# A change to a kernel

A Trainium2 kernel in raw Bass. Each change is traced through the code before it is run; then its result is given, and at the end why.

## The inputs

From the reference program:

~~~python
D_MODEL = 1024
BATCH = 1
SEQ = 256
DEPTH = 2
HEAD_DIM = 64
D_MIX = D_MODEL
RWKV_HEADS = (3 * D_MIX) // (8 * HEAD_DIM)
D_RWKV = RWKV_HEADS * HEAD_DIM
ATTN_HEADS = (3 * D_MIX) // (8 * HEAD_DIM)
D_ATTN = ATTN_HEADS * HEAD_DIM
D_CONV = D_MIX - D_RWKV - D_ATTN
DECAY_LORA = 32
ICLR_LORA = 32
GATE_LORA = 64
CONV_WIDTH = 31
DILATED_PATTERNS = ((128, 1), (512, 4), (2048, 16))
ATTN_BLOCK = 128
D_FF = 2816
NORM_EPS = 1e-6
RWKV_GN_EPS = 64e-5
CONV_LN_EPS = 1e-5
D_SHIFT = 3 * D_RWKV + DECAY_LORA + ICLR_LORA + GATE_LORA
D_IN = D_SHIFT + 3 * D_ATTN + 2 * D_CONV
DEPTH_2 = 1
D_MIX_2 = D_MODEL
ATTN_WIDTH = D_MIX_2 // 2
CONV_WIDTH_2 = D_MIX_2 // 4
POOL_WIDTH = D_MIX_2 - ATTN_WIDTH - CONV_WIDTH_2
N_ATTN_HEADS = ATTN_WIDTH // HEAD_DIM
POOL_WINDOWS = (2, 4, 8, 16)
N_POOL_GROUPS = len(POOL_WINDOWS)
POOL_GROUP = POOL_WIDTH // N_POOL_GROUPS
CONV_K = 3
MOBA_BLOCK = 256
MOBA_TOP_K = 3
NUM_BUCKETS = 32
MAX_DISTANCE = 1024
LN_EPS = 1e-5
NEG_INF = -1e30
def setup_inputs(seed=0):
    out = dict(first_inputs(seed))
    for name, value in second_inputs(seed + 1).items():
        if name != "x":
            out[name + "_2"] = value
    return out
def setup_inputs(seed=0):
    import zlib
    import numpy as np
    out = dict(_drawn_inputs(seed))
    spreads = {}
    factors = {'rwkv_w2': 4.036,
     'rwkv_k_k': 3.358,
     'rwkv_ln_b': 7.518,
     'attn_q_norm': 5.203,
     'attn_k_norm': 5.025,
     'conv_dw_b': 3.351,
     'conv_ln_b': 7.426,
     'ln1_g_2': 2.835}
    for name, (base, spread) in spreads.items():
        noise = np.random.default_rng([zlib.crc32(name.encode()), seed]).standard_normal(out[name].shape)
        drawn = base * np.exp(spread * noise) if base else spread * noise
        out[name] = __import__('jax').numpy.asarray(drawn.astype(out[name].dtype))
    for name, factor in factors.items():
        out[name] = (out[name] * factor).astype(out[name].dtype)
    return out
~~~

## The kernel

This version passes the check below. Parts that the changes do not touch are left out, as marked.

~~~python
from contextlib import ExitStack
import numpy as np
import concourse.bass as bass
from concourse import mybir
F32 = mybir.dt.float32
F32R = mybir.dt.float32r
ALU = mybir.AluOpType
ACT = mybir.ActivationFunctionType
AX = mybir.AxisListType.X
P = 128
SEQ, D, DEPTH = 256, 1024, 2
NT = SEQ // P
# ... lines 13 to 19 left out
NH1, NH2 = 6, 8
# ... lines 21 to 33 left out
assert GROUPS == 11 and NCH == 23 and DEPTH == 2
R, K, V, LORA, AQ, AK, AV, CU, CG = 0, 3, 6, 9, 10, 13, 16, 19, 21
# ... lines 36 to 40 left out
    rows, at = {}, 0
# ... lines 42 to 50 left out
def constants():
# ... lines 52 to 59 left out
    parts = {
# ... lines 61 to 70 left out
        "scan": np.broadcast_to(f(np.arange(SEQ) % CHUNK != 0), (P, SEQ)),
# ... lines 72 to 79 left out
    parts["poolw"] = np.concatenate(
        [np.concatenate([np.broadcast_to(1.0 / np.minimum(pos, w), (64, SEQ)) for w in pair], 0)
         for pair in ((2, 4), (8, 16))], 1)
    at, cols = 0, {}
# ... lines 84 to 92 left out
    hot = np.zeros((33, 384), np.float32)
    hot[bucket, np.arange(384)] = (d >= 0)
    hot[32] = np.where(d < 0, NEG, 0.0)
    heads = f(np.arange(12 * 64)[None, :] // 64 == np.arange(12)[:, None])
    return packed, cols, hot, heads
# ... lines 98 to 122 left out
SIGNALS = {
    "gain_picked": 1, "gain_psum": 1, "gain_ready": 1, "rows_picked": 1, "params_psum": 1, "params_ready": 1,
    "mu_ready": 1, "half_done": 9, "squares_done": 12, "half_mean": 6, "rms_root": 6, "normed": 6, "turned": 12,
    "h_high": 48, "h_low": 48, "prod_done": 22, "ff_high": 22, "mix_high": 4, "mix_low": 4, "gu_mm": 44,
    "low_copied": 88, "summed": 88, "silu_done": 22, "ff_ready": 22, "x_updated": 12, "proj_ready": 0,
# ... lines 128 to 130 left out
    "bonus_mm": 1, "bonus_ready": 1, "qk_sq": 1, "qk_sum": 1, "qk_root": 1, "qk_inv": 1, "k_rows": 1, "k_spread": 1,
    "k_ready": 1, "tok_mm": 10, "tok_copied": 8, "v_centred": 2, "a_mm": 2, "d_ready": 2, "mats_mm": 6,
    "mats_ready": 6, "dt_ready": 3, "inv_seed": 1, "copy_mm": 27, "add_mm": 15, "copy_done": 27, "add_done": 15,
    "pav_mm": 2, "pav_done": 2, "mat_mm": 2, "mat_done": 2, "sa_mm": 4, "sa_done": 4, "st_mm": 3, "st_done": 3,
    "cend_ready": 3, "y_mm": 2, "y_sq": 2, "y_gated": 2, "gn_var": 2, "gn_root": 2, "gn_rows": 2, "gn_spread": 2,
    "mixr_ready": 2, "score_mm": 6, "biased": 6, "maxed": 6, "exp_done": 12, "p_ready": 6, "pt_mm": 6, "pt_done": 6,
    "av_mm": 6, "mixa_ready": 3, "conv_sig": 1, "conv_acc": 1, "cl_mean": 1, "cl_sq": 1, "cl_var": 1, "cl_root": 1,
    "cl_ready": 1, "mixc_ready": 2, "pool_ready": 0, "pool_mm": 0, "taps_act": 0, "taps_picked": 0, "lag_done": 0,
    "taps_done": 0, "stats_ready": 0,
}
def build(nc, a, out):
    packed_cols = constants()[1]
    ctx = ExitStack()
    with ctx:
        def sb(name, shape):
            return ctx.enter_context(nc.sbuf_tensor(name, shape, F32))
        loaded = {n: ctx.enter_context(nc.semaphore(f"loaded_{n}")) for n in SLOTS}
        high = {n: ctx.enter_context(nc.semaphore(f"high_{n}")) for n in SLOTS}
        split = {n: ctx.enter_context(nc.semaphore(f"split_{n}")) for n in SLOTS}
        used = {n: ctx.enter_context(nc.semaphore(f"used_{n}")) for n in KINDS}
# ... lines 151 to 156 stand in the diff
        tab_in = ctx.enter_context(nc.semaphore("tab_in"))
        tab_ones = ctx.enter_context(nc.semaphore("tab_ones"))
        tab_psum = ctx.enter_context(nc.semaphore("tab_psum"))
        tab_turned = ctx.enter_context(nc.semaphore("tab_turned"))
        biasrow_mm = ctx.enter_context(nc.semaphore("biasrow_mm"))
        spread_ready = ctx.enter_context(nc.semaphore("spread_ready"))
        gain_in = ctx.enter_context(nc.semaphore("gain_in"))
        setup_done = ctx.enter_context(nc.semaphore("setup_done"))
        spread_out = ctx.enter_context(nc.semaphore("spread_out"))
        bias_in = ctx.enter_context(nc.semaphore("bias_in"))
        lora_in = ctx.enter_context(nc.semaphore("lora_in"))
        slot_free = ctx.enter_context(nc.semaphore("slot_free"))
        stored = ctx.enter_context(nc.semaphore("stored"))
        names = """gain_picked gain_psum gain_ready rows_picked params_psum params_ready mu_ready half_done squares_done
            half_mean rms_root normed turned h_high h_low prod_done ff_high mix_high mix_low gu_mm low_copied summed
            silu_done ff_ready x_updated proj_ready dve_link pool_link scaled shifted copied lora_acts lora_mm decay_sig
            iclr_sig gate_copied cum_ready exps_done kk_sq kk_sum kk_root kk_inv kk_rows kk_spread kk_ready rw_ready bonus_sq
            bonus_mm bonus_ready qk_sq qk_sum qk_root qk_inv k_rows k_spread k_ready tok_mm tok_copied v_centred
            a_mm d_ready mats_mm mats_ready dt_ready inv_seed copy_mm add_mm copy_done add_done
# ... lines 176 to 179 left out
        S = {n: ctx.enter_context(nc.semaphore(n)) for n in names}
        past = dict.fromkeys(names, 0)
# ... lines 182 to 188 left out
        cst = sb("cst", [P, list(packed_cols.values())[-1][1]])
        rows = sb("rows", [P, DEPTH, P])
# ... lines 191 to 194 left out
        hot = sb("hot", [33, 384])
# ... lines 196 to 198 left out
        hpair = ctx.enter_context(nc.sbuf_tensor("hT", [P, 2, KC, SEQ], F32R))
# ... lines 200 to 203 left out
        staged = {n: [over_work(f"{n}_{part}", 4096 * i + 2048 * j, 2048) for j, part in enumerate(("hi", "lo"))]
                  for i, n in enumerate(KINDS)}
        ffT = [over_work(f"ff_{part}", 12288 + 1024 * j, 2, 512) for j, part in enumerate(("hi", "lo"))]
        psum = [ctx.enter_context(nc.psum_tensor(f"bank{i}", [P, 512], F32)) for i in range(8)]
# ... lines 208 to 217 left out
        def const(name, parts=slice(0, P)):
            lo, hi = packed_cols[name]
            return cst[parts, lo:hi]
# ... lines 221 to 277 left out
        bias2, o = area(12288, NH2, 2 * P)
        spread = hot[0:NH2, :]
        rows2, o = area(o_ffn + 3072, 2, P)
        tab, o = area(o, 64)
        assert o <= o_ffn + 3584
        wpool, o = area(20184, 2, P)
        assert o <= WORK
        avtok2, o = area(4096, NT, 512)
        logit2, o = area(o, 2, 384)
        probT2, o = area(o, 2, 384)
        cz, o = area(o, 2, SEQ)
        pl, o = area(o, 2, 2, SEQ)
        assert o <= 8192
        rstd = small[:, 0:8]
        eps = {n: small[:, 8 + i:9 + i] for i, n in enumerate(("norm", "gn", "ln", "kk"))}
        amax, anmax, asum, arec = (small[:, 12 + 16 * i:28 + 16 * i].rearrange("p (h t) -> p h t", t=NT)
                                   for i in range(4))
        unused = small[:, 92:93]
        halfsum = small[:, 74:76]
        lnbias = small[:, 93:95]
        lnstat = small[:, 76:88].rearrange("p (a b) -> p a b", a=2)
# ... lines 299 to 308 stand in the diff
        class Chain:
            def __init__(self, eng, sem):
                self.eng, self.sem, self.n = eng, sem, 0
            def __call__(self, ins):
                self.n += 1
                ins.then_inc(self.sem, 1)
                self.eng.wait_ge(self.sem, self.n)
        class Uses:
            def __init__(self, layer):
                self.layer = layer
                self.base = lambda n: sum(FILLS[m][n] for m in range(layer))
                self.n = dict.fromkeys(SLOTS + KINDS, 0)
            def now(self, name, more=0):
                return self.base(name) + (more + self.n[name] + 1)
            def ffn(self, kind):
                for n in SLOTS:
                    self.n[n] += 6 if n.endswith("0") else 5
                for n in KINDS:
                    self.n[n] += ffn_fills(kind)[n]
            def tiles(self):
# ... lines 329 to 340 left out
        for layer in range(DEPTH):
            count = {n: 2 * (6 if n.endswith("0") else 5) for n in SLOTS}
            count |= {n: sum(ffn_fills(last_kind(layer, f))[n] for f in range(2)) for n in KINDS}
# ... lines 344 to 347 left out
        def act_high(act, uses, sl, more=0, more_kind=0, kind=None, cols=2048):
# ... lines 349 to 352 left out
        def dve_low(dve, uses, sl, more=0, kind=None, cols=2048):
# ... lines 354 to 357 left out
        def tile_ready(pe, uses, sl, more=0):
            pe.wait_ge(split[sl], uses.now(sl, more) + 1)
        def products_done(eng, uses, kind, more=0):
# ... lines 361 to 366 left out
        def fill(sp, uses, name, src, more=0):
            n = uses.now(name, more)
            sp.wait_ge(split[name], n)
            sp.sem_inc(slot_free, 1)
            width = src.shape[2]
            dst = slot[name][:, 0:src.shape[1] * width].rearrange("p (c n) -> p c n", n=width)
            sp.dma_start(dst, src).then_inc(loaded[name], 16)
# ... lines 374 to 377 left out
        def sp_ffn(sp, uses, l, wg, g0, wu, u0, wd, last="gate"):
            def gu(g, par_, more=0):
                fill(sp, uses, f"gate{par_}", columns(wg, l, g * 256 + g0), more)
                fill(sp, uses, f"up{par_}", columns(wu, l, g * 256 + u0), more)
            def dn(g, par_, more=0):
                fill(sp, uses, f"down{par_}", krows(wd, l, g * 256), more)
# ... lines 384 to 386 left out
            with sp.Fori(0, LOOPS) as it:
# ... lines 388 to 395 left out
        def sp_proj(sp, uses, l, w, per, starts):
            with sp.Fori(0, 2) as it:
                for j in range(per):
                    fill(sp, uses, PROJ_SLOTS[j], columns(w, l, starts(it, j) * P), it)
            uses.each(PROJ_SLOTS[:per], 2)
        def sp_mix(sp, uses, l, w):
            for n in range(TILES):
                fill(sp, uses, TILE_SLOTS[n], columns(w, l, STARTS[n] * P, P if n == LAST else 256), slots_before(n))
            uses.tiles()
        def sp_out(sp, uses, l, w, slots, pairs_):
            for sl, pair in zip(slots, pairs_):
                fill(sp, uses, sl, krows(w, l, pair * 256))
# ... lines 408 to 411 left out
        def over_groups(eng, body):
            body(0, 0, 0)
            body(1, 1, 0)
            with eng.Fori(0, LOOPS) as it:
                body(it * 2 + 2, 0, it + 1)
                body(it * 2 + 3, 1, it + 1)
            body(10, 0, LOOPS + 1)
        def later(g):
            return not isinstance(g, int) or g >= 2
        def first_group(g, b):
            return isinstance(g, int) and g + b + past["summed"] == 0
        def final(g):
            return isinstance(g, int) and g == GROUPS - 1
        def pe_ffn(pe, uses, f, n_norm, last="gate", gained=True, halves=True):
            b = f * GROUPS
            def wide(g, par_, more=0):
                for q, name in enumerate(("gate", "up")):
                    tile_ready(pe, uses, f"{name}{par_}", more)
                    w = [t_[:, :].rearrange("p (c n) -> p c n", n=256) for t_ in staged[name]]
# ... lines 431 to 436 stand in the diff
                                h_ready(pe, n_norm, c, gained)
                            at = slice(j * P, (j + 1) * P)
                            pe.matmul(bank[:, :], w[0][:, c, at], hpair[:, :, c, :], start=c == 0, stop=False)
                            mm = pe.matmul(bank[:, 0:SEQ], w[1][:, c, at], hT[0][:, c, :], start=False,
                                           stop=c == KC - 1)
                        if j == 0:
                            mm.then_inc(S["gu_mm"], 1)
                    mm.then_inc(used[name], 1)
            def gu(g, par_, more=0):
                if halves:
                    return wide(g, par_, more)
                if later(g):
                    pe.wait_ge(S["ff_ready"], g + (b - 1) + past["ff_ready"])
                for name, bank in (("gate", psum[par_]), ("up", psum[2 + par_])):
                    tile_ready(pe, uses, f"{name}{par_}", more)
                    w = [t_[:, :].rearrange("p (c n) -> p c n", n=256) for t_ in staged[name]]
                    for j in range(2):
                        for c in range(KC):
                            if isinstance(g, int) and g == 0 and name == "gate" and j == 0:
# ... lines 456 to 459 left out
            def down(g, par_, more=0, first=False, final_=False):
# ... lines 461 to 464 left out
                def part(j, t, h):
                    at = slice(j * SEQ + t * P, j * SEQ + (t + 1) * P)
# ... lines 467 to 469 left out
                if final_:
                    for t, h in HALVES:
                        part(0, t, h)
                        mm = part(1, t, h)
                        if (t, h) != HALVES[-1]:
                            mm.then_inc(S["half_done"], 1)
                else:
                    for j in range(2):
                        for t, h in HALVES:
                            mm = part(j, t, h)
# ... lines 480 to 492 left out
        def act_ahead(act, uses, slots=("gate0", "up0")):
            for sl in slots:
                act_high(act, uses, sl)
        def dve_ahead(dve, uses, slots=("gate0", "up0")):
            for sl in slots:
                dve_low(dve, uses, sl)
        def act_ffn(act, uses, f, last):
# ... lines 500 to 502 left out
                    act.wait_ge(S["gu_mm"], g * 2 + (2 * b + q + 1) + past["gu_mm"])
                else:
                    products_done(act, uses, ("gate", "up")[q], g)
                if not first_group(g, b):
                    act.wait_ge(S["summed"], g * 4 + (4 * b + 2 * q + j - 3) + past["summed"])
                act.activation(low[:, q, j * SEQ:(j + 1) * SEQ], psum[2 * q + j][:, SEQ:], ACT.Copy)\
                   .then_inc(S["low_copied"], 1)
            def group(g, par_, more):
                low_half(g, 0, 0)
                low_half(g, 0, 1)
                if not final(g):
                    act_high(act, uses, f"gate{1 - par_}", more + par_, g + 1)
                low_half(g, 1, 0)
                low_half(g, 1, 1)
                act.wait_ge(S["summed"], g * 4 + (4 * b + 2) + past["summed"])
                if later(g):
                    act.wait_ge(S["ff_ready"], g + (b - 1) + past["ff_ready"])
                act.activation(silu[:, par_, :], whole[:, 0, :], ACT.Silu).then_inc(S["silu_done"], 1)
                if not final(g):
                    act_high(act, uses, f"up{1 - par_}", more + par_, g + 1)
# ... lines 523 to 528 stand in the diff
            if later(g) or g + b + past["ff_ready"]:
                dve.wait_ge(S["ff_ready"], g + b + past["ff_ready"])
            dve.tensor_tensor(prod, silu[:, par_, :], up, ALU.mult).then_inc(S["prod_done"], 1)
            dve.wait_ge(S["prod_done"], g + (b + 1) + past["prod_done"])
            if later(g):
                products_done(dve, uses, "down", g - 2)
            dve.tensor_copy(ffT[0][:, par_, :], prod).then_inc(S["ff_high"], 1)
            dve.wait_ge(S["ff_high"], g + (b + 1) + past["ff_high"])
            dve.tensor_tensor(ffT[1][:, par_, :], prod, ffT[0][:, par_, :].bitcast(F32),
                              ALU.subtract).then_inc(S["ff_ready"], 1)
        def dve_ffn(dve, uses, f, last):
            b = f * GROUPS
            def sum_half(g, q, j):
                dve.wait_ge(S["low_copied"], g * 4 + (4 * b + 2 * q + j + 1) + past["low_copied"])
                at = slice(j * SEQ, (j + 1) * SEQ)
                dve.tensor_tensor(whole[:, q, at], psum[2 * q + j][:, 0:SEQ], low[:, q, at], ALU.add)\
                   .then_inc(S["summed"], 1)
            def group(g, par_, more):
                if not first_group(g, b):
                    dve.wait_ge(S["silu_done"], g + b + past["silu_done"])
                sum_half(g, 0, 0)
                sum_half(g, 0, 1)
                if not final(g):
                    dve_low(dve, uses, f"gate{1 - par_}", more + par_)
                sum_half(g, 1, 0)
                sum_half(g, 1, 1)
                dve.wait_ge(S["summed"], g * 4 + (4 * b + 4) + past["summed"])
                dve.wait_ge(S["silu_done"], g + (b + 1) + past["silu_done"])
                dve_hidden(dve, whole[:, 1, :], par_, g, b, uses)
                if not final(g):
                    dve_low(dve, uses, f"up{1 - par_}", more + par_)
                dve_low(dve, uses, f"down{par_}", more, last if final(g) else "down")
            over_groups(dve, group)
            uses.ffn(last)
        def dve_residual(dve, uses, scale, kind, n, halves=HALVES):
            for t, h in halves:
                if (t, h) != HALVES[-1]:
                    dve.wait_ge(S["half_done"], 3 * n + 2 * t + h + 1 + past["half_done"])
                else:
                    products_done(dve, uses, kind, -1)
                xs = x[:, t, h * 512:(h + 1) * 512]
                dve.scalar_tensor_tensor(xs, psum[4 + 2 * t + h][:, :], scale, xs, ALU.mult, ALU.add)\
# ... lines 571 to 580 stand in the diff
                act.wait_ge(S["squares_done"], 4 * n + 2 * t + h + 1 + past["squares_done"])
                if h == 0:
                    act.activation(halfsum[:, t:t + 1], rstd[:, 2 * t:2 * t + 1], ACT.Identity, bias=eps["norm"],
                                   scale=1.0 / D).then_inc(S["half_mean"], 1)
                else:
                    act.wait_ge(S["half_mean"], NT * n + t + 1 + past["half_mean"])
                    act.activation(rstd[:, 4 + t:5 + t], rstd[:, 2 * t + 1:2 * t + 2], ACT.Sqrt,
                                   bias=halfsum[:, t:t + 1], scale=1.0 / D).then_inc(S["rms_root"], 1)
        def dve_norm(dve, n, t, link):
            dve.wait_ge(S["rms_root"], NT * n + t + 1 + past["rms_root"])
            link(dve.reciprocal(rstd[:, 6 + t:7 + t], rstd[:, 4 + t:5 + t]))
            dve.tensor_scalar(hN[:, t, :], x[:, t, :], rstd[:, 6 + t:7 + t], None, ALU.mult)\
               .then_inc(S["normed"], 1)
        def pe_turn(pe, n, src, ready, count=None):
            for t in range(NT):
                if ready == "x_updated":
                    pe.wait_ge(S["x_updated"], 4 * (n - 1) + 2 * t + 2 + past["x_updated"])
                else:
                    pe.wait_ge(S[ready], NT * (n if count is None else count) + t + 1 + past[ready])
                for c in range(KC):
# ... lines 601 to 625 left out
        def pe_proj(pe, uses, per, n_norm, gained=True):
# ... lines 627 to 662 left out
        def pe_out(pe, uses, k, ready, slots, pairs_, steps=range(2)):
# ... lines 664 to 667 left out
            def part(j, t, h):
# ... lines 669 to 672 left out
            if k == 3:
                for t, h in HALVES:
                    part(0, t, h)
                    mm = part(1, t, h)
                    if (t, h) != HALVES[-1]:
                        mm.then_inc(S["half_done"], 1)
            else:
                for j in steps:
                    for t, h in HALVES:
                        mm = part(j, t, h)
# ... lines 683 to 689 left out
        def half(h):
            return slice(64 * (h % 2), 64 * (h % 2) + 64)
# ... lines 692 to 771 left out
        def chunk(k):
            return slice(CHUNK * k, CHUNK * (k + 1))
        def head(h):
            return slice(64 * h, 64 * h + 64)
        def bank_pair(c):
            return c // 2, slice((c % 2) * SEQ, (c % 2 + 1) * SEQ)
        def three(first):
            return [(psum[first][:, :].rearrange("p (a b) -> p a b", a=2), slice(0, 2)),
                    (psum[first + 1][:, 0:SEQ].rearrange("p (a b) -> p a b", a=1), slice(2, 3))]
# ... lines 781 to 801 left out
        def over_heads(inv, n):
            return inv.unsqueeze(2).broadcast_to([P, n, 64])
        def by_head(rows_):
            return rows_.rearrange("p c (a n) -> p (c a) n", a=2)
        def tokens(t):
            return slice(t * P, (t + 1) * P)
        def by_chunk(t, c):
            return slice(t * 192 + c * CHUNK, t * 192 + (c + 1) * CHUNK)
        def parity(a_):
            return a_.rearrange("p c (t k n) -> p k t c n", t=NT, k=2)
        def pe_tile(pe, uses, n, n_norm, parts=(0, 1)):
# ... lines 813 to 829 left out
        def pe_mix(pe, uses, n_norm, l):
# ... lines 831 to 836 left out
            def turn(i):
                w, t, bank = TURNS[i]
                for c in range(3):
                    if w == 0:
                        src = ar[:, c, t, 0, :]
                    elif w in (1, 2):
# ... lines 843 to 857 left out
            pe.wait_ge(consts_in, 16)
# ... lines 859 to 890 left out
            def mats_of(g):
                for pair in range(2):
                    for side in range(2):
                        for p in (4 * g + 2 * pair, 4 * g + 2 * pair + 1):
# ... lines 895 to 897 left out
                            at = slice(256 * pair + 128 * side, 256 * pair + 128 * (side + 1))
                            for k in range(2):
                                rows_ = slice(t * P + CHUNK * k, t * P + CHUNK * (k + 1))
# ... lines 901 to 998 left out
            for ch in range(4):
# ... lines 1000 to 1007 left out
                if ch > 0:
                    pe.wait_ge(S["mat_done"], (1 if ch == 1 else 2) + past["mat_done"])
                    pe.wait_ge(S["st_done"], ch + past["st_done"])
                    for pr in range(3):
                        at = slice(pr * P, (pr + 1) * P)
# ... lines 1013 to 1015 left out
                if ch < 3:
                    bank = psum[6 + ch % 2]
                    for pr in range(3):
                        at = slice(pr * P, (pr + 1) * P)
# ... lines 1020 to 1022 left out
                    for pr in range(3):
                        at = slice(pr * P, (pr + 1) * P)
# ... lines 1025 to 1041 left out
            def out_unit(k, i):
# ... lines 1043 to 1051 left out
                elif k == 3 and j == 1:
# ... lines 1053 to 1094 left out
        def act_mix(act, uses):
# ... lines 1096 to 1172 left out
            attention = ActAttention(act, logit, probT, BANKS1, 3)
            attention.exps(0)
            copy(11)
            uses.tiles()
            for i in range(4, 10):
                turned(i)
            attention.exps(1)
            for i, (step, b) in enumerate(GROUPS_OF_CHAIN):
                for _, _, kind, n, dst, *_ in (x for x in CHAIN if x[0:2] == (step, b)):
                    if kind == "copy":
                        act.wait_ge(S["copy_mm"], n + 1 + past["copy_mm"])
                        act.activation(chain[dst][:, 4 * b:4 * b + 4, :],
                                       psum[COPY_BANKS[n % 2]][:, 0:SEQ].rearrange("p (a b) -> p a b", a=4), ACT.Copy)\
                           .then_inc(S["copy_done"], 1)
                h = i // 4
                if i % 4 == 2:
                    attention.copy(h)
                if i % 4 == 0 and h:
                    if h + 1 < NH1:
# ... lines 1192 to 1200 stand in the diff
                act.activation(pav[:, t, :], psum[t][:, 0:384], ACT.Copy).then_inc(S["pav_done"], 1)
            for i, k in enumerate((1, 0)):
                act.wait_ge(S["mat_mm"], i + 1 + past["mat_mm"])
                act.activation(mat_[:, k, :], psum[2 + k][:, 0:384], ACT.Copy).then_inc(S["mat_done"], 1)
            for ch in range(4):
                t, rows_ = ch // 2, chunk(ch % 2)
                act.wait_ge(S["sa_mm"], ch + 1 + past["sa_mm"])
                act.activation(satok[rows_, t, :], psum[4 + t][rows_, 0:384], ACT.Copy).then_inc(S["sa_done"], 1)
                if ch == 0:
                    act_high(act, uses, OUT_SLOTS[0])
                if ch == 1:
                    act.wait_ge(S["mixa_ready"], 3 + past["mixa_ready"])
                    act_mixed(act, 3, 6)
                    act.activation(unused, eps["gn"], ACT.Sqrt)
            for k in range(2):
                act.wait_ge(S["y_mm"], k + 1 + past["y_mm"])
                act.activation(ysq[:, k, :].rearrange("p (c t n) -> p t c n", c=3, t=NT),
                               psum[k][:, 0:384].rearrange("p (t c n) -> p t c n", t=NT, c=3), ACT.Square)\
                   .then_inc(S["y_sq"], 1)
# ... lines 1220 to 1239 left out
        def dve_mix(dve, uses, link):
# ... lines 1241 to 1261 left out
            dve.wait_ge(consts_in, 16)
# ... lines 1263 to 1316 left out
            m4 = const("mask4").unsqueeze(1).broadcast_to([P, 2, 4 * CHUNK])
            blk = const("blk16").unsqueeze(1).broadcast_to([P, 4, CHUNK])
            attention = DveAttention(dve, lambda h: bias1[:, h * 256:(h + 1) * 256],
                                     lambda h, t: qkst[:, 6 * t + h:6 * t + h + 1], logit, BANKS1, link)
            def below(side):
                dve.wait_ge(S["a_mm"], side + 1 + past["a_mm"])
                for name, mask in (("D", "low16"), ("L32", "low32"), ("L64", "low64")):
                    ins = dve.tensor_tensor(chain[name][:, side::2, :],
                                            psum[6 + side][:, 0:384].rearrange("p (a b) -> p a b", a=6),
                                            const(mask).unsqueeze(1).broadcast_to([P, 6, CHUNK]), mult)
# ... lines 1327 to 1341 left out
            for t in range(NT):
# ... lines 1343 to 1347 left out
                dve.tensor_tensor(tok[3][:, t, :].rearrange("p (h n) -> p h n", h=NH1), heads_,
                                  mean.unsqueeze(2).broadcast_to([P, NH1, 64]), add).then_inc(S["v_centred"], 1)
# ... lines 1350 to 1359 left out
            dve.tensor_tensor(chain["INV"], chain["DT"], const("eye64").unsqueeze(1).broadcast_to([P, 12, CHUNK]), add)\
# ... lines 1361 to 1363 left out
            for i, (step, b) in enumerate(GROUPS_OF_CHAIN):
# ... lines 1365 to 1379 left out
                if i in (19, 20, 21):
# ... lines 1381 to 1383 left out
                    end = ec[:, :, (c + 1) * CHUNK - 1:(c + 1) * CHUNK].broadcast_to([P, 3, P])
                    dve.tensor_tensor(cend[:, c], end, pairs.unsqueeze(1).broadcast_to([P, 3, P]), mult)\
# ... lines 1386 to 1435 left out
        def pool_mixer(pool, link):
# ... lines 1437 to 1440 left out
            part, acc = proj[:, CG:CG + 2, 1:], mix[:, 6:8, :]
            def per_channel(name, i, n):
                at = ROWS[name] + 2 * i
                return par[:, at:at + 2].unsqueeze(2).broadcast_to([P, 2, n])
            link(pool.tensor_tensor(part, z, per_channel("conv_dw_w", CONV_W - 1, SEQ), mult))
            link(pool.tensor_tensor(acc, part, per_channel("conv_dw_b", 0, SEQ), add))
            for lag in range(1, CONV_W):
                n = SEQ - lag
                link(pool.tensor_tensor(part[:, :, lag:], z[:, :, 0:n], per_channel("conv_dw_w", CONV_W - 1 - lag, n),
                                        mult))
                ins = pool.tensor_tensor(acc[:, :, lag:], acc[:, :, lag:], part[:, :, lag:], add)
# ... lines 1452 to 1457 left out
        def dve_gain_turned(dve):
            dve.wait_ge(S["gain_psum"], 1 + past["gain_psum"])
            dve.tensor_copy(par[:, 0:8], psum[3][:, 0:8]).then_inc(S["gain_ready"], 1)
            dve.wait_ge(S["gain_ready"], 1 + past["gain_ready"])
# ... lines 1462 to 1480 left out
        N_ROW_DMAS = len(ROW_SOURCES) - 1 + DEPTH + 4
        def load_rows(eng):
            n = 0
            for at, src in ROW_SOURCES:
                if src is None:
                    for l in range(DEPTH):
# ... lines 1487 to 1503 left out
        SECOND = DEPTH
# ... lines 1505 to 1517 left out
        def load_ln(eng, g, b):
            for i, n in enumerate((g, b)):
                eng.dma_start(ln_gb[:, i, :], a[n].broadcast_to([P, D])).then_inc(x_in, 16)
        def pe_second(pe, uses):
# ... lines 1522 to 1526 left out
            pe_turn(pe, 0, x, "x_updated")
# ... lines 1528 to 1542 left out
            for h in range(NH2):
                if h + 2 < NH2:
# ... lines 1545 to 1551 left out
            attention.value(NH2 - 1)
# ... lines 1553 to 1562 left out
        def act_second(act, uses):
# ... lines 1564 to 1585 left out
            for h in range(NH2):
                if h + 1 < NH2:
# ... lines 1588 to 1592 left out
            attention.out_(NH2 // 2 - 1)
# ... lines 1594 to 1608 left out
            def group(g, par_, more):
# ... lines 1610 to 1616 left out
                for q, bank in enumerate((psum[2 + par_], psum[par_])):
                    for j in range(2):
                        at = slice(j * SEQ, (j + 1) * SEQ)
# ... lines 1620 to 1637 left out
            act.activation(unused, eps["ln"], ACT.Sqrt)
            for t in range(NT):
                act.wait_ge(S["stats_ready"], NT * n + t + 1 + past["stats_ready"])
                act.activation(rstd[:, t:t + 1], lnvar[:, t, 1:2], ACT.Sqrt, bias=eps["ln"])\
                   .then_inc(S["rms_root"], 1)
        def dve_ln(dve, uses, kind, n, link):
            def residual(t):
                for h in range(2):
                    if (t, h) != HALVES[-1]:
                        dve.wait_ge(S["half_done"], 3 * n + 2 * t + h + 1 + past["half_done"])
                    else:
                        products_done(dve, uses, kind, -1)
                    xs = x[:, t, h * 512:(h + 1) * 512]
                    ins = dve.scalar_tensor_tensor(xs, xs, ALPHA, psum[4 + 2 * t + h][:, :], ALU.mult, ALU.add)
                link(ins)
            def stats(t):
                for h in range(2):
                    ins = dve.bn_stats(lnstat[:, h, :], x[:, t, h * 512:(h + 1) * 512])
                link(ins)
                dve.bn_aggr(lnvar[:, t, :], lnstat).then_inc(S["stats_ready"], 1)
                dve.wait_ge(S["stats_ready"], NT * n + t + 1 + past["stats_ready"])
            def centred(t):
                if t == 0:
                    dve.wait_ge(x_in, 16 * (1 + 2 * n + 2))
                link(dve.scalar_tensor_tensor(x[:, t, :], x[:, t, :], lnvar[:, t, 0:1], ln_gb[:, 0, :],
                                              ALU.subtract, ALU.mult))
            def scaled(t):
                dve.wait_ge(S["rms_root"], NT * n + t + 1 + past["rms_root"])
                link(dve.reciprocal(rstd[:, 4 + t:5 + t], rstd[:, t:t + 1]))
                dve.scalar_tensor_tensor(x[:, t, :], x[:, t, :], rstd[:, 4 + t:5 + t], ln_gb[:, 1, :],
                                         ALU.mult, ALU.add).then_inc(S["normed"], 1)
            residual(0)
            stats(0)
            centred(0)
            residual(1)
            scaled(0)
            stats(1)
            centred(1)
            scaled(1)
        def dve_second(dve, uses, link):
            dve_ahead(dve, uses, PROJ_SLOTS[:1])
            dve_residual(dve, uses, 0.5, last_kind(DEPTH - 1, 1), -1)
            dve.wait_ge(S["params_psum"], 1 + past["params_psum"])
            dve.tensor_copy(par2[:, 0:2, :].rearrange("p a b -> p (a b)"), psum[0][:, 0:88])
            dve.tensor_copy(par2[:, 2:4, :].rearrange("p a b -> p (a b)"), psum[0][:, 128:216])
            dve.tensor_copy(par2c, psum[0][:, 216:224]).then_inc(S["params_ready"], 1)
            dve_turned(dve, 0, None)
# ... lines 1685 to 1690 left out
            for h in range(NH2):
                if h + 1 < NH2:
# ... lines 1693 to 1740 left out
        def pool_second(pool, link):
            mult, add = ALU.mult, ALU.add
            pool.wait_ge(S["x_updated"], past["x_updated"])
# ... lines 1744 to 1750 left out
            part = proj[:, CC2:CC2 + 2, 1:]
            for lag in (1, 2):
                for c in range(2):
                    i = 2 * (2 - lag) + c
                    ins = pool.tensor_scalar(part[:, c, lag:], cz[:, c, 0:SEQ - lag], par2c[:, i:i + 1], None, mult)
                link(ins)
                link(pool.tensor_tensor(mix[:, 4:6, lag:], mix[:, 4:6, lag:], part[:, :, lag:], add))
            pool.tensor_tensor(mix[:, 4:6, :], mix[:, 4:6, :], proj[:, CB2:CB2 + 2, 1:], mult)\
                .then_inc(S["mixc_ready"], 1)
            p_ = proj[:, PI2:PI2 + 2, 1:]
            u, v = pl[:, 0], pl[:, 1]
            link(pool.tensor_copy(u, p_))
            link(pool.tensor_tensor(u[:, :, 1:], u[:, :, 1:], p_[:, :, 0:SEQ - 1], add))
            link(pool.tensor_copy(v, u))
            link(pool.tensor_tensor(v[64:P, 0, 2:], v[64:P, 0, 2:], u[64:P, 0, 0:SEQ - 2], add))
            link(pool.tensor_tensor(v[:, 1, 2:], v[:, 1, 2:], u[:, 1, 0:SEQ - 2], add))
            link(pool.tensor_copy(u, v))
            link(pool.tensor_tensor(u[:, 1, 4:], u[:, 1, 4:], v[:, 1, 0:SEQ - 4], add))
            link(pool.tensor_copy(v, u))
            link(pool.tensor_tensor(v[64:P, 1, 8:], v[64:P, 1, 8:], u[64:P, 1, 0:SEQ - 8], add))
            link(pool.tensor_tensor(v, v, const("poolw").rearrange("p (a b) -> p a b", a=2), mult))
# ... lines 1772 to 1778 stand in the diff
                sp_ffn(sp, uses, l, a["ffn1_w_gate"], 0, a["ffn1_w_up"], 0, a["ffn1_w_down"])
                load_loras(sp, l)
                sp_mix(sp, uses, l, a["w_in"])
                sp_out(sp, uses, l, a["w_out"], OUT_SLOTS, OUT_PAIRS)
                sp_ffn(sp, uses, l, a["ffn2_w_gate"], 0, a["ffn2_w_up"], 0, a["ffn2_w_down"], last_kind(l, 1))
# ... lines 1784 to 1790 stand in the diff
            sp_ffn(sp, uses, 0, a["w_up_2"], DFF, a["w_up_2"], 0, a["w_down_2"])
        @block.gpsimd
        def _(pool):
            for n, v in (("norm", NORM_EPS), ("gn", GN_EPS), ("ln", LN_EPS), ("kk", 1e-12)):
                pool.memset(eps[n], v)
            pool.memset(proj[:, :, 0:1], 0.0).then_inc(setup_done, 1)
            pool.wait_ge(setup_done, 1)
            pool.memset(tab[32:33, 0:NH2], 1.0).then_inc(tab_ones, 1)
            load_rows(pool)
            link = Chain(pool, S["pool_link"])
            for l in range(DEPTH):
                layer_begins(l)
                pool.wait_ge(S["params_ready"], 1 + past["params_ready"])
                pool_mixer(pool, link)
            layer_begins(SECOND)
            pool_second(pool, link)
        @block.scalar
        def _(act):
            act.dma_start(cst[:, 0:P], a["consts"][:, 0:P]).then_inc(ident_in, 16)
# ... lines 1810 to 1816 stand in the diff
                uses = Uses(l)
                if l:
                    act_ahead(act, uses, ("gate0",))
# ... lines 1820 to 1825 stand in the diff
                act_ffn(act, uses, 0, "gate")
                act_ahead(act, uses, PROJ_SLOTS[:1])
                act_norm(act, 1)
                act.wait_ge(S["params_ready"], 1 + past["params_ready"])
                act_turned(act, 1, "norm_mix")
                act_ahead(act, uses, PROJ_SLOTS[1:2])
                act_mix(act, uses)
                if l == DEPTH - 1:
                    act_second_loads(act)
                act_ahead(act, uses, ("gate0",))
                act_norm(act, 2)
                act_turned(act, 2, "norm_ffn2")
                act_ahead(act, uses, ("up0",))
                act_ffn(act, uses, 1, last_kind(l, 1))
            layer_begins(SECOND)
            act_second(act, Uses(SECOND))
        @block.vector
        def _(dve):
            for n in SLOTS:
                dve.sem_inc(split[n], 1)
            dve.wait_ge(setup_done, 1)
# ... lines 1847 to 1854 stand in the diff
                uses = Uses(l)
                dve_pick_gain(dve, l)
                if l:
                    dve_ahead(dve, uses, ("gate0",))
                    dve_residual(dve, uses, 0.5, last_kind(l - 1, 1), -1, HALVES[:3])
                dve_norm(dve, 0, 0, link)
                if l:
                    dve_residual(dve, uses, 0.5, last_kind(l - 1, 1), -1, HALVES[3:])
                dve_gain_turned(dve)
                dve_norm(dve, 0, 1, link)
# ... lines 1865 to 1870 stand in the diff
                dve_ahead(dve, uses, PROJ_SLOTS[:1])
                dve_residual(dve, uses, 0.5, "gate", 0, HALVES[:3])
                dve_norm(dve, 1, 0, link)
                dve_residual(dve, uses, 0.5, "gate", 0, HALVES[3:])
                dve_rows_turned(dve)
                dve_norm(dve, 1, 1, link)
                dve_turned(dve, 1, "norm_mix")
                dve_ahead(dve, uses, PROJ_SLOTS[1:2])
                dve_mix(dve, uses, link)
                dve_ahead(dve, uses, ("gate0",))
                dve_residual(dve, uses, 1.0, "down", 1, HALVES[:3])
                dve_norm(dve, 2, 0, link)
                dve_residual(dve, uses, 1.0, "down", 1, HALVES[3:])
                dve_norm(dve, 2, 1, link)
                dve_turned(dve, 2, "norm_ffn2")
                dve_ahead(dve, uses, ("up0",))
                dve_ffn(dve, uses, 1, last_kind(l, 1))
            layer_begins(SECOND)
            dve_second(dve, Uses(SECOND), link)
        @block.tensor
        def _(pe):
            for n in KINDS:
                pe.sem_inc(used[n], 1)
# ... lines 1894 to 1902 stand in the diff
                pe.wait_ge(S["gain_picked"], 1 + past["gain_picked"])
                if l:
# ... lines 1905 to 1910 stand in the diff
                  .then_inc(S["params_psum"], 1)
                pe_turn(pe, 1, hN, "normed")
                pe_mix(pe, uses, 1, l)
                pe_turn(pe, 2, hN, "normed")
                pe_ffn(pe, uses, 1, 2, last_kind(l, 1))
            layer_begins(SECOND)
            pe_second(pe, Uses(SECOND))
INS = ["x", "norm_ffn1", "ffn1_w_gate", "ffn1_w_up", "ffn1_w_down", "norm_mix", "w_in", "shift_mu", "rwkv_w0",
       "rwkv_w2", "rwkv_a0", "rwkv_a2", "rwkv_g2", "rwkv_k_k", "rwkv_k_a", "rwkv_r_k", "rwkv_ln_w", "rwkv_ln_b",
       "attn_q_norm", "attn_k_norm", "conv_dw_w", "conv_dw_b", "conv_ln_w", "conv_ln_b", "w_out", "norm_ffn2",
       "ffn2_w_gate", "ffn2_w_up", "ffn2_w_down", "w_in_2", "conv_w_2", "w_pool_2", "pool_scale_2", "w_out_2",
       "ln1_g_2", "ln1_b_2", "w_up_2", "ffn_conv_w_2", "ffn_conv_b_2", "w_down_2", "ln2_g_2", "ln2_b_2",
       "rel_bias_2"]
def kernel(**inputs):
    import concourse.bacc as bacc
    from concourse.bass_utils import run_bass_kernel_spmd
    nc = bacc.Bacc("TRN2", target_bir_lowering=False, num_devices=1)
    packed, _, hot, heads = constants()
    arrays = {f"in_{n}_dram": np.ascontiguousarray(inputs[n]) for n in INS}
    arrays["in_consts_dram"] = packed
    arrays["in_hot_dram"] = hot
    arrays["in_heads_dram"] = heads
    args = {n: nc.dram_tensor(f"in_{n}_dram", arrays[f"in_{n}_dram"].shape, F32, kind="ExternalInput").ap()
            for n in INS + ["consts", "hot", "heads"]}
# ... lines 1935 to 1938 left out
~~~

## The check

Each version is built for the chip and then run in the instruction-level simulator with its race detector on. The run must end, and the outputs must be finite and agree with the reference within bounds. A version can fail by a data race, a semaphore race, a deadlock, NaN or inf, wrong values, a read of memory that it has not written, or a refusal by the build. The simulator fills memory that was never written with NaN and refuses most reads of bytes that still belong to an earlier tile.

## Change 1, to the kernel above

~~~diff
--- before.py
+++ after.py
@@ -151,6 +151,7 @@
         ident_in = ctx.enter_context(nc.semaphore("ident_in"))
         consts_in = ctx.enter_context(nc.semaphore("consts_in"))
         x_in = ctx.enter_context(nc.semaphore("x_in"))
+        x_in_1 = ctx.enter_context(nc.semaphore("x_in_1"))
         rows_in = ctx.enter_context(nc.semaphore("rows_in"))
         wpool_in = ctx.enter_context(nc.semaphore("wpool_in"))
         second_in = ctx.enter_context(nc.semaphore("second_in"))
@@ -299,10 +300,12 @@
         lnvar = small[:, 88:92].rearrange("p (a b) -> p a b", a=2)
         block = ctx.enter_context(nc.Block())
         scratch = nc.dram_tensor("bias_scratch", [P, NH2, 384], F32)
-        def act_bias_out(act):
-            act.wait_ge(spread_ready, 1)
-            act.dma_start(scratch.ap().rearrange("p h x -> h p x"), spread.unsqueeze(1).broadcast_to([NH2, P, 384]))\
-               .then_inc(spread_out, 16)
+        def act_bias_out(act, part):
+            if part == 0:
+                act.wait_ge(spread_ready, 1)
+            at = slice(4 * part, 4 * part + 4)
+            act.dma_start(scratch.ap().rearrange("p h x -> h p x")[at],
+                          spread[at].unsqueeze(1).broadcast_to([4, P, 384])).then_inc(spread_out, 16)
         def col(name, i=0):
             c = ROWS[name] + i
             return par[:, c:c + 1]
@@ -431,6 +434,8 @@
                     for j in range(2):
                         if not first_group(g, b):
                             pe.wait_ge(S["summed"], g * 4 + (4 * b + 2 * q + j - 3) + past["summed"])
+                        elif (q, j) == (1, 1):
+                            pe.wait_ge(spread_ready, 1)
                         bank = psum[2 * q + j]
                         for c in range(KC):
                             if isinstance(g, int) and g == 0 and name == "gate" and j == 0:
@@ -523,6 +528,8 @@
                     act_high(act, uses, f"down{par_}", more, g)
                 else:
                     act_high(act, uses, f"down{par_}", more, g + 1, last)
+                if (uses.layer, f) == (DEPTH - 1, 1) and isinstance(g, int) and g < 2:
+                    act_bias_out(act, g)
             over_groups(act, group)
             uses.ffn(last)
         def dve_hidden(dve, up, par_, g, b, uses):
@@ -571,10 +578,10 @@
                    .then_inc(S["x_updated"], 1)
         def act_norm(act, n):
             act.activation(unused, eps["norm"], ACT.Sqrt)
-            if n + past["x_updated"] == 0:
-                act.wait_ge(x_in, 16)
             for t, h in HALVES:
-                if n + past["x_updated"]:
+                if n + past["x_updated"] == 0:
+                    act.wait_ge((x_in, x_in_1)[t], 16)
+                else:
                     act.wait_ge(S["x_updated"], 4 * (n - 1) + 2 * t + h + 1 + past["x_updated"])
                 act.activation(hN[:, t, h * 512:(h + 1) * 512], x[:, t, h * 512:(h + 1) * 512], ACT.Square,
                                accum_out=rstd[:, 2 * t + h:2 * t + h + 1]).then_inc(S["squares_done"], 1)
@@ -1192,9 +1199,6 @@
                         attention.exps(h + 1)
                     if h % 2 == 0:
                         attention.out_(h // 2 - 1)
-                if i == 12:
-                    if uses.layer == DEPTH - 1:
-                        act_bias_out(act)
             attention.out_(2)
             for t in range(NT):
                 act.wait_ge(S["pav_mm"], t + 1 + past["pav_mm"])
@@ -1772,7 +1776,8 @@
             pool.tensor_tensor(u, v, p_, ALU.subtract).then_inc(S["pool_ready"], 1)
         @block.sync
         def _(sp):
-            sp.dma_start(x[:, :, :], a["x"][0].rearrange("(t p) n -> p t n", p=P)).then_inc(x_in, 16)
+            for t in range(NT):
+                sp.dma_start(x[:, t, :], a["x"][0, t * P:(t + 1) * P, :]).then_inc((x_in, x_in_1)[t], 16)
             for l in range(DEPTH):
                 layer_begins(l)
                 uses = Uses(l)
@@ -1784,7 +1789,7 @@
             layer_begins(SECOND)
             uses = Uses(SECOND)
             sp_proj(sp, uses, 0, a["w_in_2"], 5, start2)
-            sp.wait_ge(spread_out, 16)
+            sp.wait_ge(spread_out, 32)
             pitch = NH2 * 384
             sp.dma_start(bias2, bass.AP(scratch, P - 1, [[pitch - 1, P], [384, NH2], [1, 2 * P]])).then_inc(bias_in, 16)
             sp_out(sp, uses, 0, a["w_out_2"], OUT2_SLOTS, OUT2_PAIRS)
@@ -1810,7 +1815,6 @@
             act.dma_start(rows[0:8, :, :], a["norm_ffn1"].rearrange("l (r p) -> r l p", p=P)).then_inc(gain_in, 16)
             act.dma_start(tab[0:NH2, 32:64], a["rel_bias_2"]).then_inc(tab_in, 16)
             act.dma_start(hot[:, :], a["hot"]).then_inc(tab_in, 16)
-            act.dma_start(cst[:, P:], a["consts"][:, P:]).then_inc(consts_in, 16)
             act.wait_ge(setup_done, 1)
             for l in range(DEPTH):
                 layer_begins(l)
@@ -1820,6 +1824,7 @@
                 act_norm(act, 0)
                 if l == 0:
                     act_ahead(act, uses, ("gate0",))
+                    act.dma_start(cst[:, P:], a["consts"][:, P:]).then_inc(consts_in, 16)
                 act.wait_ge(S["gain_ready"], 1 + past["gain_ready"])
                 act_turned(act, 0, "norm_ffn1")
                 act_ahead(act, uses, ("up0",))
@@ -1847,8 +1852,6 @@
             dve.wait_ge(gain_in, 16)
             dve.wait_ge(tab_psum, 1)
             dve.tensor_copy(tab[0:32, 0:NH2], psum[0][0:32, 256:256 + NH2]).then_inc(tab_turned, 1)
-            dve.wait_ge(biasrow_mm, 1)
-            dve.tensor_copy(spread, psum[1][0:NH2, 0:384]).then_inc(spread_ready, 1)
             link = Chain(dve, S["dve_link"])
             for l in range(DEPTH):
                 layer_begins(l)
@@ -1865,6 +1868,9 @@
                 if l == 0:
                     dve_ahead(dve, uses, ("gate0",))
                 dve_turned(dve, 0, "norm_ffn1")
+                if l == 0:
+                    dve.wait_ge(biasrow_mm, 1)
+                    dve.tensor_copy(spread, psum[3][0:NH2, 0:384]).then_inc(spread_ready, 1)
                 dve_ahead(dve, uses, ("up0",))
                 dve_ffn(dve, uses, 0, "gate")
                 dve_pick_rows(dve, l)
@@ -1894,9 +1900,6 @@
             pe.wait_ge(ident_in, 16)
             pe.wait_ge(tab_in, 32)
             pe.transpose(psum[0][0:32, 256:256 + NH2], tab[0:NH2, 32:64], ident[0:NH2, 0:NH2]).then_inc(tab_psum, 1)
-            pe.wait_ge(tab_turned, 1)
-            pe.wait_ge(tab_ones, 1)
-            pe.matmul(psum[1][0:NH2, 0:384], tab[0:33, 0:NH2], hot[:, :], start=True, stop=True).then_inc(biasrow_mm, 1)
             for l in range(DEPTH):
                 layer_begins(l)
                 uses = Uses(l)
@@ -1905,6 +1908,12 @@
                     pe.wait_ge(S["summed"], past["summed"])
                 pe.transpose(psum[3][:, 0:8], row_now[0:8, :], ident[0:8, 0:8]).then_inc(S["gain_psum"], 1)
                 pe_turn(pe, 0, hN, "normed")
+                if l == 0:
+                    pe.wait_ge(tab_turned, 1)
+                    pe.wait_ge(tab_ones, 1)
+                    pe.wait_ge(S["gain_ready"], 1)
+                    pe.matmul(psum[3][0:NH2, 0:384], tab[0:33, 0:NH2], hot[:, :], start=True, stop=True)\
+                      .then_inc(biasrow_mm, 1)
                 pe_ffn(pe, uses, 0, 0)
                 pe.wait_ge(S["rows_picked"], 1 + past["rows_picked"])
                 pe.transpose(psum[3][:, 0:NROWS], row_now[0:NROWS, :], ident[0:NROWS, 0:NROWS])\
~~~

### Trace

1. The hunks, in order.
 - New semaphore `x_in_1`.
 - `act_bias_out(act, part)` writes heads 0-3 or 4-7 of `scratch`, with 16 on `spread_out` each; only part 0 waits `spread_ready`.
 - `wide` gains a wait on `spread_ready` at `(q, j) == (1, 1)` of the first group.
 - The ACT ffn `group` calls `act_bias_out` for layer 1, f=1, g 0 and 1.
 - `act_norm` waits `(x_in, x_in_1)[t]` in the first norm.
 - The call at `i == 12` of the ACT mixer goes.
 - `x` is loaded by two DMAs.
 - SP waits `spread_out` 32.
 - The `cst[:, P:]` load moves behind the first `act_norm`.
 - The DVE copy into `spread` moves behind `dve_turned` of layer 0 and reads bank 3.
 - The PE bias matmul moves behind `pe_turn` of layer 0 and writes `psum[3][0:8, 0:384]`.

2. The `x` load. Each DMA moves `[128, 1024]`, so both sides match in shape. `x_in` gets 16 from t=0 and `x_in_1` gets 16 from t=1. ACT waits the right one before each Square. Does DVE read `x[:, 1, :]` unordered? `dve_norm(dve, 0, 1, link)` waits `rms_root` at 2, whose increment ACT issues after waiting `x_in_1` and on `half_mean` and `squares_done`. The order is carried through. The later residual writes of `x` come after that on DVE too.

3. `x_in` is also counted by `load_ln`, and `dve_ln` waits `16 * (1 + 2 * n + 2)`, which is 48 for n=0. One load of 16 plus two of 16 still makes 48, since the second half counts elsewhere. Had both halves used `x_in`, that wait could have passed early; the separate name avoids it.

4. The constants. Every printed first use of the late columns sits behind `wait_ge(consts_in, 16)` in `pe_mix` and `dve_mix`; the pool's `poolw` read comes after `x_updated`, which DVE raises later than its own wait. Here the readers are ordered by `consts_in`, not by this DMA's issue position, so moving it removes no wait. Can ACT be held before issuing it? `act_norm(act, 0)` needs `x_in`, `x_in_1` and its own semaphores, and `act_ahead` needs the `gate0` load from SP. None needs `consts_in`. Only `ident`, the first P columns, is needed earlier, and that has `ident_in`.

5. Bank 3 on PE, layer 0. The sequence is the gain transpose into `psum[3][:, 0:8]`, `pe_turn`, waits on `tab_turned`, `tab_ones` and `gain_ready` 1, then the bias matmul. DVE reads the gain in `dve_gain_turned` and raises `gain_ready`, so that reader is finished. K=33, M=8, N=384 fp32 fits a bank, and `start=True` overwrites. Next DVE reads bank 3 after `biasrow_mm`. Who writes bank 3 next? `bank = psum[2 * q + j]` gives 3 only for (1,1), and there PE now waits `spread_ready` 1. Banks 0 and 1 may be filled meanwhile without touching bank 3.

6. Does that wait fire in the right trip? `first_group` needs `g + b + past["summed"] == 0`, true only at layer 0, f=0, g=0. Trip g=1 waits `summed` at 4 + 0 + 2 + 1 - 3 = 4 for (1,1), the ordinary rule. Looped g gives False from `first_group`, and g=10 follows the same formula. `pe_ffn(pe, uses, 0, 0)` has `halves=True`, so `wide` is the path used.

7. Do `pe_turn`'s banks include bank 3? Its transposes are left out. The printed readers argue for 4 to 7: `dve_second` reads `psum[0]` while its t=0 turn may run, residuals free banks `4 + 2 * t + h` in step with t, and `wide` writes bank 0 from c=0 on. This remains unseen; no printed line places a turn in bank 3.

8. Deadlock around the new waits. DVE: both norms, `dve_ahead` gate0, `dve_turned`, wait `biasrow_mm`, copy, then `up0`'s low half. PE: `pe_turn` needs `normed`, raised before; its three waits are met by earlier DVE and pool work; the matmul needs nothing from the copy. PE then runs `gate0` and needs `up0`, which DVE stages after the copy. No cycle. The pool raises `tab_ones` before `load_rows`.

9. The operands of the moved matmul. `tab` is in the work area, at 3328 columns past `o_ffn`, inside 3584. Might an ffn buffer overwrite it before the read? The exact layout is left out. DVE writes ffn buffers only after its wait on `biasrow_mm`. ACT's `low_half` needs `gu_mm`, which PE raises after the bias matmul, and `silu` needs `summed` from DVE. `act_ahead` and `dve_ahead` on gate0 write the staged gate area, `4096 * i` with i the place in `KINDS`, at most 12288 columns in, below the ffn area as far as `ffT` at 12288 shows. `hot` is its own tensor; its overwrite by the `spread` copy waits for the matmul that reads it.

10. Removed waits. PE formerly waited `tab_turned` before `pe_turn`; this guarded DVE's read of `psum[0][0:32, 256:264]`. The wait now stands before `pe_ffn`, the first printed writer of bank 0. Bank 1 is no longer used by the bias row.

11. The scratch DMAs. Slices 0:4 and 4:8 match `[4, 128, 384]` on both sides and cover 8 heads. Calls at g=0 and g=1 occur once each, as both are Python ints and `uses.layer` is 1. `act_second` has layer 2. Part 1 follows part 0's `spread_ready` wait on the same queue. Two DMAs share `spread_out`, but SP waits the full 32, and the Trainium skill's DMA page says the full increment means all data landed; no wait uses 16.

12. Is `bias2` at columns 12288 to 14336, over `ffT`, filled too early now? Its gate comes later than before, and `sp_proj` of the second program still stands in front with its `split` waits. SP reaches the wait after issuing all of layer 1's fills, so ACT's ffn2 can run to raise 32.

13. Weighing. Nothing printed breaks. The riskiest new access is the bias row in bank 3 between gain and the `up` products; `pe.wait_ge(S["gain_ready"], 1)` and the `elif` wait on `spread_ready` close it. The residual doubt is the unseen bank choice of `pe_turn`. The forecast is that the version passes.

Verdict before the run: it passes the check (chance of passing: 88 in 100).

### Result

The version passed the check. It also gave the right result on a Trainium2 chip.

## Why change 1 passed

A near version failed with a semaphore race:

~~~text
SemaphoreRace: Activation (I-1026) waits for semaphore $123 x_in >= 16, which can be met by SP (I-61) (incremented it to 16) and also by SP (I-62) (incremented it to 32): on hardware the wait may pass after either.
~~~

From that version to this one:

~~~diff
--- before.py
+++ after.py
@@ -152,4 +152,5 @@
         consts_in = ctx.enter_context(nc.semaphore("consts_in"))
         x_in = ctx.enter_context(nc.semaphore("x_in"))
+        x_in_1 = ctx.enter_context(nc.semaphore("x_in_1"))
         rows_in = ctx.enter_context(nc.semaphore("rows_in"))
         wpool_in = ctx.enter_context(nc.semaphore("wpool_in"))
@@ -580,5 +581,5 @@
             for t, h in HALVES:
                 if n + past["x_updated"] == 0:
-                    act.wait_ge(x_in, 16 * (t + 1))
+                    act.wait_ge((x_in, x_in_1)[t], 16)
                 else:
                     act.wait_ge(S["x_updated"], 4 * (n - 1) + 2 * t + h + 1 + past["x_updated"])
@@ -1662,5 +1663,5 @@
             def centred(t):
                 if t == 0:
-                    dve.wait_ge(x_in, 16 * (NT + 2 * n + 2))
+                    dve.wait_ge(x_in, 16 * (1 + 2 * n + 2))
                 link(dve.scalar_tensor_tensor(x[:, t, :], x[:, t, :], lnvar[:, t, 0:1], ln_gb[:, 0, :],
                                               ALU.subtract, ALU.mult))
@@ -1777,5 +1778,5 @@
         def _(sp):
             for t in range(NT):
-                sp.dma_start(x[:, t, :], a["x"][0, t * P:(t + 1) * P, :]).then_inc(x_in, 16)
+                sp.dma_start(x[:, t, :], a["x"][0, t * P:(t + 1) * P, :]).then_inc((x_in, x_in_1)[t], 16)
             for l in range(DEPTH):
                 layer_begins(l)
~~~

The easiest place to break was the split load of `x`. Two SP DMAs, `x[:, 0, :]` and `x[:, 1, :]`, can be in flight together, and ACT must read the first before the second is needed.

`act.wait_ge((x_in, x_in_1)[t], 16)`, paired with `.then_inc((x_in, x_in_1)[t], 16)`, gives each half its own semaphore, so each wait has one DMA that can meet it. The message shows the fault: a wait is a semaphore race when an increment that it did not count can also meet it and is ordered neither after the wait nor after the increments that the wait counted.

The near version put both DMAs on `x_in` and waited `16 * (t + 1)`. ACT's wait (I-1026) for 16 could be met by SP I-61 or by SP I-62. The Trainium skill's DMA page supports this: with two DMAs in flight on one semaphore, early engine completions of the second can fill the count before the first has landed, and issue order on a queue is not completion order.

Because `x_in` now carries only one half, `dve_ln` waits `16 * (1 + 2 * n + 2)`: 16 plus two `load_ln` DMAs of 16 makes 48 for n=0. The near version's `16 * (NT + 2 * n + 2)` made 64, consistent with its own increments.

In the moved bias matmul, `gain_ready` and `spread_ready` order bank 3's printed neighbours.

The trace in hindsight. The forecast was right. Step 2 came nearest to the deciding point, "ACT waits the right one before each Square", but did not say that two in-flight DMAs on one semaphore could let the t=0 wait pass early. Step 3 gave the separate name only a later benefit, at the 48 count in `dve_ln`; the near version's fault was at ACT's wait for 16.

Recounted and sound: 48 in step 3, 4 for `summed` in step 6, 32 for `spread_out` in step 11. Step 7 rests on the left-out bank choice in `pe_turn`, and steps 9 and 12 lean on an unprinted layout. The passing run shows no conflict there, and the chip run gave the right result.

To carry over. When one DMA load is split into several in flight, check that each partial wait can be met only by its own part: give the parts separate semaphores, then recount every later wait on the shared one.
